# A change to a kernel

A Trainium2 kernel in raw Bass. Each change is traced through the code before it is run; then its result is given, and at the end why.

## The inputs

From the reference program:

~~~python
D_MODEL = 1024
BATCH = 1
SEQ = 512
DEPTH = 2
N_EVEN = (DEPTH + 1) // 2
N_ODD = DEPTH // 2
Q_BLOCK = 128
RMS_EPS = 1e-6
NEG_INF = -1e30
FOX_HEADS = 8
FOX_HEAD_DIM = 64
FOX_WIDTH = FOX_HEADS * FOX_HEAD_DIM
FORGET_BIAS_MEAN = 3.0
MLA_HEADS = 8
MLA_NOPE_DIM = 64
MLA_ROPE_DIM = 32
MLA_V_DIM = 64
MLA_Q_RANK = 384
MLA_KV_RANK = 256
ROPE_THETA = 10000.0
EVEN_IN_WIDTH = 3 * FOX_WIDTH + FOX_HEADS + MLA_Q_RANK + MLA_KV_RANK + MLA_ROPE_DIM
EVEN_MIX_WIDTH = FOX_WIDTH + MLA_HEADS * MLA_V_DIM
DIFF_HEADS = 8
DIFF_HEAD_DIM = 64
DIFF_V_DIM = 2 * DIFF_HEAD_DIM
ODD_IN_WIDTH = 4 * DIFF_HEADS * DIFF_HEAD_DIM + DIFF_HEADS * DIFF_V_DIM
ODD_MIX_WIDTH = DIFF_HEADS * DIFF_V_DIM
D_FF = 2816
CONV_WIDTH = 3
DEPTH_2 = 1
N_MIXERS = 2
DN_HEAD_DIM = 128
DN_HEADS = D_MODEL // DN_HEAD_DIM
DN_WIDTH = DN_HEADS * DN_HEAD_DIM
DN_CONV = 4
DN_CHUNK = 64
DN_IN = 4 * DN_WIDTH + 2 * DN_HEADS
SWA_HEAD_DIM = 64
SWA_HEADS = D_MODEL // SWA_HEAD_DIM
WINDOW = 128
def setup_inputs(seed=0):
    out = dict(first_inputs(seed))
    for name, value in second_inputs(seed + 1).items():
        if name != "x":
            out[name + "_2"] = value
    return out
def setup_inputs(seed=0):
    import zlib
    import numpy as np
    out = dict(_drawn_inputs(seed))
    spreads = {}
    factors = {'odd_lambda_k1': 2.72,
     'ffn_conv_b': 3.096,
     'norm_mix_2': 6.371,
     'norm_mlp_2': 18.443,
     'norm_final_2': 8.071,
     'dn_norm_w_2': 23.086}
    for name, (base, spread) in spreads.items():
        noise = np.random.default_rng([zlib.crc32(name.encode()), seed]).standard_normal(out[name].shape)
        drawn = base * np.exp(spread * noise) if base else spread * noise
        out[name] = jnp.asarray(drawn.astype(out[name].dtype))
    for name, factor in factors.items():
        out[name] = (out[name] * factor).astype(out[name].dtype)
    return out
~~~

## The kernel

This version passes the check below. Parts that the changes do not touch are left out, as marked.

~~~python
from contextlib import ExitStack
import numpy as np
import concourse.bass as bass
import concourse.mybir as mybir
F32 = mybir.dt.float32
F32R = mybir.dt.float32r
LOG_EXP = "natural_log_exp_and_others"
ACT = mybir.ActivationFunctionType
ALU = mybir.AluOpType
AX = mybir.AxisListType
P = 128
SEQ, DM = 512, 1024
KT = DM // P
TT = SEQ // P
H = 8
# ... lines 16 to 72 left out
    def tick(self, name, event=None, by=1):
        s = self.sem(name)
        self.count[name] += by
        if event is not None:
            assert self.open is not None or self.again or event not in self.found, event
            self.found.setdefault(event, (name, self.count[name], 0))
            if self.open is not None:
                self.open.append((event, self.count[name]))
        return s, by
    def at(self, event, i=None):
        if self.known is None:
            return self.sem("first_build"), 1
        name, value, stride = self.known[event]
        if i is None:
            return self.sem(name), value
        return self.sem(name), i * stride + value
# ... lines 89 to 99 left out
        before, self.open = dict(self.count), []
# ... lines 101 to 110 left out
def build(nc, dram, known):
    ctx = ExitStack()
    with ctx:
        ev = Events(nc, ctx, known)
        tick, at = ev.tick, ev.at
        sem = ev.sem
        place = [((nc.sbuf_base + 63) // 64) * 64]
        def sb(name, shape, dt=F32, where=None):
            size = 4 * int(np.prod(shape[1:]))
            if where is None:
                where = place[0]
                place[0] += size
            assert where + size <= nc.sbuf_usable_end, (name, where + size - nc.sbuf_usable_end)
            return nc.alloc_sbuf_tensor_at(name, shape, dt, offset=where)
        x = sb("x", [P, KT, SEQ])
        h_at = place[0]
        hH = sb("hH", [P, KT, SEQ], F32R)
        hL = sb("hL", [P, KT, SEQ], F32R)
        raw = [sb(f"raw{s}", [P, SLOT]) for s in range(2)]
        wH = [sb(f"wH{s}", [P, SLOT], F32R) for s in range(2)]
        wL = [sb(f"wL{s}", [P, SLOT], F32R) for s in range(2)]
        y_at = place[0]
        y = sb("y", [P, KT, SEQ])
        const = sb("const", [P, 768])
        vec = sb("vec", [P, NVEC])
        sq_at = place[0]
        sq = sb("sq", [P, 2, SEQ])
        ss = sb("ss", [P, SEQ])
        dg = sb("dg", [P, TT, P])
        small = sb("small", [P, 64])
        stat = sb("stat", [P, 64])
        base = place[0]
        ident, ones, window = const[:, 0:P], const[:, P:2 * P], const[:, 2 * P:]
        eps = small[:, 60:61]
        rinv = dg[:].rearrange("p t n -> p (t n)")
        wide_sums = ("ffn_pre0", "ffn_pre1", "mix2", "mlp2")
        def stage(items):
            place[0] = base
            return [sb(*it) for it in items]
        xin, = stage([("xin", [P, TT, DM])])
        xout = sb("xout", [P, TT, DM], F32, base + 4 * 2 * MLP_GROUP * SEQ)
        cqH, cqL, misc, rope, prob, qF, kF, vF, cB, vM = stage([
            ("cqH", [P, 5, SEQ], F32R), ("cqL", [P, 5, SEQ], F32R), ("misc", [P, SEQ]), ("rope", [P, 2, SEQ]), ("prob", [P, 2, 1280]),
            ("qF", [P, 4, SEQ]), ("kF", [P, 4, SEQ]), ("vF", [P, TT, 512]), ("cB", [P, 2, 2, SEQ]), ("vM", [P, TT, 512])])
        cq_at, qF_at = base + 4 * 5 * SEQ, base + 4 * (13 * SEQ + 2 * 1280)
        cqRaw = sb("cqRaw", [P, 5, SEQ], F32, cq_at)
        foxH, foxL = sb("foxH", [P, 4, SEQ], F32R, qF_at), sb("foxL", [P, 4, SEQ], F32R, qF_at + 4 * 4 * SEQ)
        gate_rows = sb("gate_rows", [P, SEQ], F32, qF_at + 4 * 16 * SEQ)
        rank_inverse = sb("rank_inverse", [P, 2, SEQ], F32, qF_at + 4 * 18 * SEQ)
        qM, kM = sb("qM", [P, H, SEQ], F32, h_at), sb("kM", [P, H, SEQ], F32, h_at + 4 * H * SEQ)
        mH, mL, ft = stage([("mH", [P, MLP_GROUP, SEQ], F32R), ("mL", [P, MLP_GROUP, SEQ], F32R), ("ft", [P, 8, SEQ])])
        vO, dist, probO, lamt, dH, dL, qk = stage([
            ("vO", [P, TT, DM]), ("dist", [P, SEQ]), ("probO", [P, 2, 2, 1280]), ("lamt", [P, 128]),
            ("dH", [P, H, SEQ], F32R), ("dL", [P, H, SEQ], F32R), ("qk", [P, 2, 2, SEQ])])
        qkv, S, dconst, tok, lt, dec, attnBlk, kTok = stage([
            ("qkv", [P, 24, SEQ]), ("S", [P, H, P]), ("dconst", [P, 784]), ("tok", [P, 24, 32]),
            ("lt", [P, SEQ]), ("dec", [P, SEQ]), ("attnBlk", [P, 2, 8, P]), ("kTok", [P, 2, 8, P])])
# ... lines 168 to 174 stand in the diff
        wbaH, wbaL = sb("wbaH", [P, P], F32R, kTok_at + 4 * (P + SEQ)), sb("wbaL", [P, P], F32R, kTok_at + 4 * (2 * P + SEQ))
        oH, oL = sb("oH", [P, KT, SEQ], F32R, base), sb("oL", [P, KT, SEQ], F32R, base + 4 * 16 * SEQ)
        wide_at = {"ffn0_up0": (10752, 18944), "ffn1_up0": (10752, 18944), "odd_in": (59456, 20480), "dn_qkv": (59456, 20480)}
        wide = {name: [sb(f"{name}_second{f}", [P, SLOT], F32R, base + at_) for f, at_ in enumerate(ats)] for name, ats in wide_at.items()}
        late_half = {name: [sb(f"{name}_late{f}", [P, SLOT // 2], F32R, base + at_) for f, at_ in enumerate((67648, 28672))]
                     for name in ("odd_in", "dn_qkv")}
        xT = ss
# ... lines 182 to 188 stand in the diff
        gates_raw, gates_abs, gates_log = (tok[:, m:m + 2, :].rearrange("p a b -> p (a b)").rearrange("p (k n) -> p k n", k=8)
                                       for m in (12, 14, 16))
        coef, q_floor, o_sums, o_inv = tok[:, 19, 0:8], tok[:, 20, :], tok[:, 21, :], tok[:, 22, :]
        PT = y[:].rearrange("p (a j) n -> p a j n", a=2)
        bank = [ctx.enter_context(nc.psum_tensor(f"bank{b}", [P, 512], F32)) for b in range(8)]
        w_in = [sem(f"weights_loaded{s}") for s in range(2)]
        w_hi, w_split = sem("weights_hi"), sem("weights_split")
        mm_done, evac = sem("tile_done"), sem("tile_evacuated")
        block = ctx.enter_context(nc.Block())
        def v(name, k=0, n=1):
            return vec[:, VEC[name] + k:VEC[name] + k + n]
        def vr(name, i, n=1):
            return vec[:, bass.ds(i + VEC[name], n)]
        def ptile(buf, u, e, i):
            o = P * (i * (i + 1) // 2)
            return buf[:, u % 2, e, o:o + P * (i + 1)]
        def pair_tile(e, i):
            o = P * (i * (i + 1) // 2)
            return prob[:, e, o:o + P * (i + 1)]
        def half(e):
            return slice(64 * e, 64 * e + 64)
        def head(u, e):
            return slice(64 * (2 * u + e), 64 * (2 * u + e) + 64)
        def pair_slot(m):
            g, n = m // 4, m % 4
# ... lines 214 to 228 left out
        def part(a):
            return slice(64 * a, 64 * a + 64)
        def token_half(f):
            return slice(256 * f, 256 * f + 256)
        def chunk(n):
            return slice(64 * n, 64 * n + 64)
        def blocks(ap):
            return ap.rearrange("p (n i) -> p n i", n=8)
        def over_free(cols):
            return cols.unsqueeze(2).to_broadcast([P, 8, 64])
        def over_chunks(m):
            return m.unsqueeze(1).to_broadcast([P, 8, 64])
# ... lines 241 to 303 left out
        def diff_tiles(t, delay):
            return [(h, i) for h in range(H) for i in reversed(range(TT)) if diff_slot(h, i) + delay == t]
        def value_tiles(t):
            return [(h, i) for h in range(H) for i in reversed(range(TT)) if value_slot(h, i) == t]
        def heads_at(t, delay):
            return [h for h in range(H) if value_slot(h, 0) + delay == t]
# ... lines 310 to 319 left out
        def _(sp):
            def load(name, n, j, s):
                w = WIDTH[name]
                sp.dma_start(raw[s][:, 0:w].unsqueeze(1),
                             dram[name].rearrange("u p c -> p u c")[:, bass.ds(j, 1), :]).then_inc(w_in[s], 16)
            def first_weights(j):
                cols = slice(*PIECES[j])
                ins = sp.dma_start(raw[0][:, cols], dram["even_in"][0, :, cols])
# ... lines 328 to 331 left out
            def features(k):
                sp.dma_start(x[:, k, :], dram["x"][:, k, :]).then_inc(*tick(f"loaded_x{k}", f"in.x{k}", 16))
            sp.dma_start(vec[:, 0:8], dram["vec"][:, 0:8]).then_inc(*tick("loaded_gain", "in.gain", 16))
# ... lines 335 to 343 left out
            sp.dma_start(raw[1][:, 0:SLOT // 2], dram["even_in"][1, :, 0:SLOT // 2]).then_inc(*tick("second_loaded", "in.second", 16))
            sp.dma_start(raw[1][:, SLOT // 2:], dram["even_in"][1, :, SLOT // 2:]).then_inc(w_in[1], 16)
            sp.dma_start(const[:], dram["const"]).then_inc(*tick("loaded_const", "in.const", 16))
            sp.dma_start(vec[:, 8:], dram["vec"][:, 8:]).then_inc(*tick("loaded_vec", "in.vec", 16))
# ... lines 348 to 371 left out
            for t in range(3):
                for half in range(2):
                    sp.wait_ge(*at(f"out.copied{t}.{half}"))
                sp.dma_start(dram["out"][t * P:(t + 1) * P, :], xout[:, t, :]).then_inc(*tick(f"stored{t}", f"out.stored{t}", 16))
# ... lines 376 to 378 left out
        def _(pe):
            mm = nc.tensor.matmul
            def three(out, w, xv, first, last, swap=False, joined=False):
                (a, b), (c, d) = (xv, w) if swap else (w, xv)
                mm(out, a, c, start=first, stop=False, skip_group_check=joined)
                mm(out, a, d, start=False, stop=False, skip_group_check=joined)
                return mm(out, b, c, start=False, stop=last, skip_group_check=joined)
# ... lines 386 to 408 left out
            def first_two_units(tag, post, prev, name):
# ... lines 410 to 419 left out
                def high(s, k, cols):
                    for tl in range(2):
                        for part_ in w(s, k, tl):
                            mm(bank[2 * s + tl][:, cols], part_, hH[:, k, cols], start=fresh[s, tl], stop=False, skip_group_check=True)
                            fresh[s, tl] = False
                def low(s, k, cols, last=False):
                    for tl in range(2):
                        ins = mm(bank[2 * s + tl][:, cols], w(s, k, tl)[0], hL[:, k, cols], start=False, stop=last, skip_group_check=True)
# ... lines 428 to 455 left out
            def wide_sums_of_half(post, prev, f):
                cols = token_half(f)
                pe.wait_ge(*at(f"{prev}.ss6.{f}"))
                mm(bank[5 + f][:, cols], ones, ss[:, cols], start=True, stop=False, skip_group_check=True)
                pe.wait_ge(*at(f"{prev}.sq7.{f}"))
                mm(bank[5 + f][:, cols], ones, sq[:, 1, cols], start=False, stop=True, skip_group_check=True)\
                    .then_inc(*tick("sums_pe", f"{post}.sum{f}"))
            def sums_of_half(post, prev, f):
                pe.wait_ge(*at(f"{prev}.ss6.{f}"))
                for t in range(2 * f, 2 * f + 2):
                    mm(bank[7][:, t:t + 1], ss[:, t * P:(t + 1) * P], ones[:, 0:1], start=t == 2 * f, stop=False, skip_group_check=True)
                pe.wait_ge(*at(f"{prev}.sq7.{f}"))
                for t in range(2 * f, 2 * f + 2):
                    last = mm(bank[7][:, t:t + 1], sq[:, 1, t * P:(t + 1) * P], ones[:, 0:1],
# ... lines 470 to 500 left out
            def token_sums(tag, event, i=None):
                pe.wait_ge(*at(event, i))
                if tag in wide_sums:
                    mm(bank[6][:], ones, ss[:], start=True, stop=True).then_inc(*tick("sums_pe", f"{tag}.sum{KT - 1}"))
                    return
                for t in range(TT):
                    last = mm(bank[7][:, t:t + 1], ss[:, t * P:(t + 1) * P], ones[:, 0:1], start=True, stop=True)
# ... lines 508 to 572 left out
            def spread_tokens(b, col, blocks_=TT):
                for t in range(blocks_):
                    last = mm(bank[b][:, t * P:(t + 1) * P], stat[:, col + t:col + t + 1].to_broadcast([P, P]), ident,
# ... lines 576 to 597 left out
            def pair_scores(m):
# ... lines 599 to 615 left out
                for e in range(2):
                    if g < 4:
                        q, k = qF[half(e), g, i * P:n], kF[half(e), g, 0:n]
                    else:
                        rows = slice(0, (96, P)[e])
                        q, k = qM[rows, 2 * (g - 4) + e, i * P:n], kM[rows, 2 * (g - 4) + e, 0:n]
                        if e:
                            pe.wait_ge(*at(f"pair.biased{m - 1}.1"))
                    mm(bank[2 + e][:, 0:n], q, k, start=True, stop=True).then_inc(*tick("pair_pe", f"pair.scores{m}.{e}"))
            def pair_turn(m):
                i = TT - 1 - m % 4
                for e in range(2):
# ... lines 628 to 632 left out
                    for j in range(i + 1):
                        last = nc.tensor.transpose(bank[4 + e][:, j * P:(j + 1) * P], pair_tile(e, i)[:, j * P:(j + 1) * P], ident)
                    last.then_inc(*tick("pair_pe", f"pair.turned{m}.{e}"))
            def pair_values(g):
# ... lines 637 to 640 left out
                for j in range(TT):
                    for e in range(2):
                        last = mm(bank[6][half(e), j * P:], (vF if g < 4 else vM)[:, j, head(g % 4, e)], PT[:, e, j, j * P:],
                                  start=j == 0, stop=j == TT - 1, skip_group_check=True)
                last.then_inc(*tick("pair_pe", f"pair.values{g}"))
            def rank_sum(what, squares):
# ... lines 647 to 649 left out
                mm(bank[7][:], ones, squares, start=True, stop=True).then_inc(*tick("sums_pe", f"{what}.sums"))
# ... lines 651 to 664 left out
            for n in range(3):
                mm(bank[6][:], sq[:, 0, 0:P], sq[:, 0, :], start=True, stop=True)
# ... lines 667 to 773 left out
            def diff_scores(h, i):
# ... lines 775 to 781 left out
                for e in range(2):
                    last = mm(bank[2 + e][:, 0:n], qk[half(e), h % 2, 0, i * P:n], qk[half(e), h % 2, 1, 0:n], start=True, stop=True)
                last.then_inc(*tick("diff_pe", f"diff.scores{h}.{i}"))
            def diff_turn(h, i):
# ... lines 786 to 792 left out
                for j in range(i + 1):
                    last = nc.tensor.transpose(bank[4][:, j * P:(j + 1) * P], ptile(probO, h, 0, i)[:, j * P:(j + 1) * P], ident)
                last.then_inc(*tick("diff_pe", f"diff.turned{h}.{i}"))
            def diff_values(h, i):
# ... lines 797 to 801 left out
                for j in range(i + 1):
                    last = mm(bank[6 + h % 2][:, i * P:(i + 1) * P], PT[:, h % 2, j, i * P:(i + 1) * P], vO[:, j, h * P:(h + 1) * P],
                              start=j == 0, stop=j == i)
                last.then_inc(*tick("diff_pe", f"diff.values{h}.{i}"))
            def diff_back(h):
# ... lines 807 to 811 left out
                for t in range(TT):
                    last = nc.tensor.transpose(bank[5][:, t * P:(t + 1) * P], sq[:, h % 2, t * P:(t + 1) * P], ident)
# ... lines 814 to 845 left out
            for t, (u, tl, k) in enumerate(begin):
                diff_events(12 * 16 + t)
                if k == 0:
# ... lines 849 to 852 left out
                    else:
                        pe.wait_ge(*at(f"diff.biased{H - 1}.0.1"))
# ... lines 855 to 860 left out
            def squares_summed(what, p, out):
                pe.wait_ge(*at(f"dn.{what}sq{p}"))
                for n in range(8):
                    for e in range(2):
                        o = P * (n % 4) + 64 * e
                        last = mm(out[part(e), n:n + 1], sq[:, n // 4, o:o + 64], ones[:, 0:1], start=True, stop=True)
# ... lines 867 to 870 left out
            def third(tl, k):
# ... lines 872 to 875 left out
                if (tl, k) == (0, 7):
# ... lines 877 to 880 left out
                    last.then_inc(*tick("dn_gate_pe", "dn.ba_rows"))
                if (tl, k) == (1, 5):
                    pe.wait_ge(*at("dn.ba_scaled"))
                    for n in range(8):
                        for e in range(2):
                            last = mm(bank[6][part(e), 8 * n:8 * n + 8], rows16[0:16, chunk(n)], pick16[:, 8 * e:8 * e + 8],
                                      start=True, stop=True)
                    last.then_inc(*tick("dn_gate_pe", "dn.ba"))
                    squares_summed("k", 0, bank[7][:, 0:8])
            pe.wait_ge(w_split, n0 + 3)
            unit_tiles(0, KT, hH, hL, 4, within=third)
            def dense(name, u, tl, k):
                n, l = UNIT0[name] + u, 2 * u + tl
                if k == 0:
                    if tl == 0:
                        pe.wait_ge(w_split, n + 1)
                    if (name, u) == ("dn_qkv", 3):
                        pe.wait_ge(evac, t0 + tl + 1)
                    else:
                        pe.wait_ge(evac, TILE0[name] + l - 1)
                c = slice(k * 256 + tl * P, k * 256 + tl * P + P)
                last = three(bank[tl][:], (wH[n % 2][:, c], wL[n % 2][:, c]), (hH[:, k, :], hL[:, k, :]), k == 0, k == KT - 1)
                if k == KT - 1:
                    last.then_inc(mm_done, 1)
            def gates(t):
                if t == 4:
                    pe.wait_ge(*at("dn.gates"))
                    mm(bank[6][:, 64:96], prefix, tok[:, 17, :], start=True, stop=True)
                    mm(bank[6][:, 96:128], chunk_mask, tok[:, 17, :], start=True, stop=True)
                    for e in range(2):
# ... lines 911 to 919 stand in the diff
                    squares_summed("k", p, bank[4][:, 0:8])
            def grams(p, b, kind, event):
                for n in range(8):
                    for e in range(2):
                        last = mm(bank[b][part(e), chunk(n)], key(p, e, n), (key, query)[kind](p, e, n), start=True, stop=True)
                last.then_inc(*tick("dn_prep_pe", event))
            def small(b, left, right, event):
                for n in range(8):
                    for e in range(2):
                        last = mm(bank[b][part(e), chunk(n)], left[part(e), chunk(n)], right[part(e), chunk(n)], start=True, stop=True)
                last.then_inc(*tick("dn_prep_pe", event))
            def to_tokens(p, f, kind, event):
                for n in range(4):
                    last = nc.tensor.transpose(bank[4][:, n * P:(n + 1) * P], (value if kind else keys)(p, 4 * f + n), ident)
                last.then_inc(*tick("dn_prep_pe", event))
            def prep(p, t):
                if t == 0:
                    if p == 0:
                        pe.wait_ge(evac, t0 + 6)
# ... lines 939 to 945 stand in the diff
                    else:
                        pe.wait_ge(*at(f"dn.y{p - 1}.5"))
                    grams(p, 3, 0, f"dn.kk{p}")
                    if p:
                        pe.wait_ge(*at(f"dn.silu{6 * p + 3}"))
                        grams(p, 2, 1, f"dn.qk{p}")
                if t == 4 and p == 0:
                    pe.wait_ge(*at(f"dn.din{p}"))
                    pe.wait_ge(*at(f"dn.silu{6 * p + 3}"))
                    grams(p, 2, 1, f"dn.qk{p}")
                for rnd in range(1, 6):
                    if t == 4 + 4 * rnd:
                        pe.wait_ge(*at(f"dn.x{p}.{rnd - 1}"))
                        if rnd == 1:
                            squares_summed("q", p, bank[4][:, 0:8])
                            pe.wait_ge(*at(f"dn.attn{p}"))
                        small(2, lt, xT, f"dn.lx{p}.{rnd}")
                    if t == 6 + 4 * rnd:
                        pe.wait_ge(*at(f"dn.t{p}.{rnd}"))
                        small(3, dec, yT, f"dn.xx{p}.{rnd}")
                if t == 10:
                    pe.wait_ge(*at(f"dn.qs{p}"))
                    to_tokens(p, 0, 0, f"dn.k{p}.0")
                if t == 14:
                    pe.wait_ge(*at(f"dn.kt{p}.0"))
# ... lines 971 to 978 left out
            def scan_read(p, n):
                for e in range(2):
# ... lines 981 to 983 left out
                    mm(bank[5 + e][:, P * e:P * e + P], key_query(p, e, n), S[:, 2 * p + e, :], start=True, stop=True)\
                        .then_inc(*tick("scan_pe", f"scan.ws{p}.{n}.{e}"))
            def scan_solve(p, n):
# ... lines 987 to 991 left out
                mm(bank[5][:, 2 * P:3 * P], yBlk[:, p % 2, n, :], R, start=True, stop=True).then_inc(*tick("scan_pe", f"scan.v{p}.{n}"))
            def scan_write(p, n):
# ... lines 994 to 997 left out
                mm(bank[7][:, 0:2 * P], kTok[:, p % 2, n, :], vBlk[:].rearrange("p e d -> p (e d)"), start=True, stop=True)\
# ... lines 999 to 1001 left out
                mm(bank[6][:, 0:P], attnBlk[:, p % 2, n, :], vNew[:], start=True, stop=True).then_inc(*tick("scan_pe", f"scan.at{p}.{n}"))
            def head_back(p, f):
# ... lines 1004 to 1006 left out
                for n in range(4):
                    last = nc.tensor.transpose(bank[4][:, n * P:(n + 1) * P], output(p, 4 * f + n), ident)
# ... lines 1009 to 1042 left out
            def turned(t, ks):
                for kk in ks:
                    last = nc.tensor.transpose(bank[(5, 0)[t % 2] + kk // 4][:, kk % 4 * P:kk % 4 * P + P], y[:, kk, t * P:(t + 1) * P], ident)
# ... lines 1046 to 1096 left out
        def _(act):
# ... lines 1098 to 1260 left out
            def normed_out(name, down, following):
# ... lines 1262 to 1270 left out
                for l in range(6):
                    if l == 4 and down:
                        nc.scalar.preload_act_table_set(LOG_EXP)
# ... lines 1274 to 1315 left out
            nc.scalar.preload_act_table_set(LOG_EXP)
# ... lines 1317 to 1319 left out
            act.dma_start(rope[:], dram["rope"]).then_inc(*tick("loaded_rope", "in.rope", 16))
            def gate_bias(g):
# ... lines 1322 to 1325 left out
                act.dma_start(cB[:, g % 2, :, :], dram["gate_rows"][2 * g:2 * g + 2, :].unsqueeze(0).to_broadcast([P, 2, SEQ]))\
                    .then_inc(*tick(f"gate_loaded{g}", f"gate.bias{g}", 16))
            act.wait_ge(*at("gate.min"))
            gate_log = prob[0:H, 0, 0:512]
            a(gate_log, misc[0:H, :], ACT.Abs, bias=v("b_forget")[0:H, :]).then_inc(*tick("gate_act", "gate.abs"))
# ... lines 1331 to 1334 left out
            act.wait_ge(*at("gate.rows"))
            act.dma_start(dram["gate_rows"], gate_rows[0:H, :]).then_inc(*tick("gate_stored", "gate.stored", 16))
# ... lines 1337 to 1362 left out
            for t in range(34, 240):
# ... lines 1364 to 1370 left out
                if 146 <= t < 162 and t % 2 == 0:
# ... lines 1372 to 1374 left out
                    if l == 0:
                        act.wait_ge(*at("rope.key"))
                        for e in range(2):
                            rows = slice(64 * (1 - e), 64 * (1 - e) + 32)
                            act.dma_start(kM[rows, e::2, :], misc[64:96, :].unsqueeze(1).to_broadcast([32, 4, SEQ]))\
# ... lines 1380 to 1445 left out
            act.dma_start(dist[:], dram["dist"]).then_inc(*tick("loaded_dist", "in.dist", 16))
# ... lines 1447 to 1499 left out
            act.dma_start(wba[:], dram["wba"]).then_inc(*tick("loaded_wba", "in.wba", 16))
            act.dma_start(dconst[:], dram["dconst"]).then_inc(*tick("loaded_dconst", "in.dconst", 16))
# ... lines 1502 to 1505 left out
            a(identD[:], ident, ACT.Copy)
# ... lines 1507 to 1509 left out
                if l >= 2:
                    act.wait_ge(*at(f"dn.silu{l - 2}"))
                a(y[:, l % 2, :], y[:, 2 + l % 2, :], ACT.Copy, scale=conv_col(3, l)).then_inc(*tick("dn_conv_act", f"dn.tap3.{l}"))
            def silu(l):
                act.wait_ge(*at(f"dn.tap0.{l}"))
                a(home(l), blocks(y[:, l % 2, :]), ACT.Silu).then_inc(*tick("dn_conv_act", f"dn.silu{l}"))
            def silu_z(l):
                evacuated("dn_z", l)
                a(z_tile(l), z_tile(l), ACT.Silu).then_inc(*tick("dn_z_act", f"dn.silu_z{l}"))
            def squares_of(what, p, kind, *clear):
                act.wait_ge(*at(f"dn.silu{6 * p + 2 * kind + 1}"))
                for event in clear:
                    act.wait_ge(*at(event))
                a(sq[:].rearrange("p a (n e i) -> p (a n) e i", n=4, e=2), quarters(p)[:, :, 1:3] if kind == 0 else quarters(p)[:, :, 0:4:3],
                  ACT.Square).then_inc(*tick("dn_sq_act", f"dn.{what}sq{p}"))
            def key_norm(p):
                act.wait_ge(*at(f"dn.ksum{p}"))
                a(lnss[:, p, :], bank[4][:, 0:8] if p else bank[7][:, 0:8], ACT.Ln, bias=eps)\
                    .then_inc(*tick("dn_scalar_act", f"dn.lnss{p}"))
            def key_exponents(p):
                act.wait_ge(*at(f"dn.exponents{p}"))
                for e in range(2):
                    last = a(key_size[part(1 - e), 8 * p:8 * p + 8], lnss[part(e), p, :], ACT.Exp, scale=0.5)
                last.then_inc(*tick("dn_scalar_act", f"dn.size{p}"))
                a(expo[:, p, 1, :], expo[:, p, 1, :], ACT.Exp).then_inc(*tick("dn_scalar_act", f"dn.expo{p}"))
# ... lines 1535 to 1540 stand in the diff
                act.wait_ge(*at("dn.expabs"))
                a(gates_abs, gates_abs, ACT.Ln, bias=1.0).then_inc(*tick("dn_gate_act", "dn.ln"))
            def gates(t):
                if t == 5:
                    act.wait_ge(*at("dn.base"))
                    for e in range(2):
                        last = a(gl[:, e::2, :], bank[6][:, 256 + 32 * e:288 + 32 * e].rearrange("p (q n) -> p q n", q=4), ACT.Exp)
                    last.then_inc(*tick("dn_gate_act", "dn.totals"))
                    a(tok[:, 2, :], tok[:, 1, :], ACT.Exp).then_inc(*tick("dn_gate_act", "dn.egc"))
# ... lines 1550 to 1556 stand in the diff
                else:
                    act.wait_ge(*at(f"dn.din{p - 1}"))
                for e in range(2):
# ... lines 1560 to 1568 stand in the diff
                        act.wait_ge(*at(f"dn.k{p}.{f}"))
                        a(kTok[:, p % 2, 4 * f:4 * f + 4, :], bank[4][:].rearrange("p (n d) -> p n d", n=4), ACT.Copy)\
                            .then_inc(*tick("dn_prep_act", f"dn.kt{p}.{f}"))
            def scan(p, n):
                if n == 0:
                    act.wait_ge(*at(f"dn.expo{p}"))
                act.wait_ge(*at(f"scan.v{p}.{n}"))
                for e in range(2):
                    last = a(vBlk[part(e), e, :], bank[5][part(e), 2 * P:3 * P], ACT.Copy, scale=expo[part(e), p, 1, n:n + 1])
                last.then_inc(*tick("scan_act", f"scan.vd{p}.{n}"))
                a(vNew[:], bank[5][:, 2 * P:3 * P], ACT.Copy).then_inc(*tick("scan_act", f"scan.vn{p}.{n}"))
            def scan_read(p, n):
                act.wait_ge(*at(f"scan.ws{p}.{n}.1"))
                for e in range(2):
                    rows = part(e)
                    a(output(p, n)[rows, :], bank[5 + e][rows, P * e:P * e + P], ACT.Copy, scale=tok[rows, 2, 8 * p + n:8 * p + n + 1])\
                        .then_inc(*tick("scan_act", f"scan.read{p}.{n}.{e}"))
            def o_squared(p, f):
                act.wait_ge(*at(f"scan.o{p}.{4 * f + 3}"))
                act.wait_ge(*at(f"dn.os2.{f}" if p == 3 else f"dn.qsum{p + 1}" if f == 0 else f"dn.ksum{p + 2}" if p < 2 else "dn.qsum3"))
                a(sq[:, f, :].rearrange("p (n d) -> p n d", n=4), outputs(p, f), ACT.Square).then_inc(*tick("dn_sq_act", f"dn.osq{p}.{f}"))
            def head_hi(p, f):
                act.wait_ge(*at(f"dn.gated{p}.{f}"))
                a(o_half(oH, p, f), z_half(p, f), ACT.Copy).then_inc(*tick("dn_back_act", f"dn.hi{p}.{f}"))
            hi_early("dn_qkv", 3)
            for l in (0, 1):
                tap3(l)
            for l in (0, 1):
                silu(l)
            squares_of("k", 0, 0)
            for l in (2, 3):
                tap3(l)
            silu(2)
            softplus()
            key_norm(0)
            tap3(4)
            silu(3)
            for t in range(208 + len(out_begin)):
                for p, n in scans_at(t, 0):
                    scan_read(p, n)
# ... lines 1609 to 1615 stand in the diff
                        gate_rows_in(p)
                for p in range(4):
                    prep(p, t - prep_slot(p))
                for l in range(4, 24):
                    if t == conv_slot(l) + 1 and l > 4:
                        tap3(l)
                    if t == conv_slot(l) + (8 if l > 4 else 14):
                        silu(l)
                for l in range(8):
# ... lines 1625 to 1633 stand in the diff
                for p, f in halves_at(t, squared_at):
                    o_squared(p, f)
                for cols, _, slot, (p, f) in roots:
                    if t == slot:
                        act.wait_ge(*at(f"dn.var{p}.{f}"))
                        nc.scalar.preload_act_table_set(LOG_EXP)
                        a(o_inv[:, cols], o_inv[:, cols], ACT.Ln, scale=1.0 / P).then_inc(*tick("dn_scalar_act", f"dn.log{p}.{f}"))
                        act.wait_ge(*at(f"dn.log{p}.{f}"))
                        a(o_inv[:, cols], o_inv[:, cols], ACT.Exp, scale=-0.5).then_inc(*tick("dn_scalar_act", f"dn.inverse{p}.{f}"))
                for p, f in halves_at(t - 2, back_at):
                    head_hi(p, f)
                if (t % 16 in (3, 5) and t < 208) or t in (209, 211):
                    u, f = t // 16 + 4, (t % 16 // 5 if t < 208 else t // 211)
                    hi_early(*(("dn_qkv", u) if u < 12 else ("dn_z", u - 12) if u < 16 else ("dn_out", u - 16)), f=f)
                if t == 219:
                    act.wait_ge(*at("dn_out.first_half"))
                    hi_half(UNIT0["dn_out"] + 2, 0)
            for i in ev.loop(act, 2, peel=2):
                for a_ in range(4):
                    if i * 4 + a_ == 0:
                        act.wait_ge(mm_done, TILE0["dn_out"] + 2)
                        hi_half(UNIT0["dn_out"] + 2, 1)
                    if i * 4 + a_ == 1:
                        hi_early("dn_out", 3)
                    if i * 4 + a_ == 6:
                        hi_early("dn_out", 4)
# ... lines 1660 to 1708 left out
            act.dma_start(dram["out"][3 * P:4 * P, :], xout[:, 3, :]).then_inc(*tick("stored3", "out.stored3", 16))
        @block.vector
        def _(dve):
# ... lines 1712 to 1938 left out
            def even_evict(l):
# ... lines 1940 to 1942 left out
                if value_unit("even_in", u):
                    c = 256 * (u // 7)
                    ins = tt(vF[:, 2 * tl:2 * tl + 2, c:c + 256], b[:].rearrange("p (t n) -> p t n", t=2),
                             stat[:, 56 + 2 * tl:58 + 2 * tl].unsqueeze(2).to_broadcast([P, 2, 256]), ALU.mult)
# ... lines 1947 to 1993 left out
            gate_log, gate_z, gate_one = (prob[0:H, c // 2, 512 * (c % 2):512 * (c % 2) + 512] for c in range(3))
            dve.wait_ge(evac, 1)
            nc.vector.memset(gate_one, 1.0)
            chain(ts(gate_z, misc[0:H, :], v("b_forget")[0:H, :], 0.0, ALU.add, ALU.min), "gate_dve", "gate.min")
# ... lines 1998 to 2002 left out
            ts(gate_rows[0:H, :], gate_log, -1.0, None, ALU.mult).then_inc(*tick("gate_dve", "gate.rows"))
# ... lines 2004 to 2093 left out
            def odd_evict(l):
# ... lines 2095 to 2097 left out
                if u % 3 == 2:
                    c = 256 * (u // 3)
                    tt(vO[:, 2 * tl:2 * tl + 2, c:c + 256], b[:].rearrange("p (t n) -> p t n", t=2),
                       stat[:, 56 + 2 * tl:58 + 2 * tl].unsqueeze(2).to_broadcast([P, 2, 256]), ALU.mult).then_inc(evac, 1)
# ... lines 2102 to 2127 left out
            def over_tiles(cols):
                return cols.unsqueeze(2).to_broadcast([P, TT, P])
# ... lines 2130 to 2186 left out
            tt(wbaL[:], wba[:], wbaH[:].bitcast(F32), ALU.subtract).then_inc(*tick("dn_gate_dve", "dn.wba"))
# ... lines 2188 to 2208 left out
                stt(y[:, l % 2, d:], y[:, 2 + l % 2, 0:SEQ - d], conv_col(n, l), y[:, l % 2, d:],
                    ALU.mult, ALU.add).then_inc(*tick("dn_conv_dve", f"dn.tap{n}.{l}"))
            def gate_inputs():
                dve.wait_ge(*at("dn.ba"))
                by8 = bank[6][:, 0:64].rearrange("p (n k) -> p k n", k=8)
                tt(gates_raw, by8, v("dt_bias", 0, 8).unsqueeze(2).to_broadcast([P, 8, 8]), ALU.add)\
                    .then_inc(*tick("dn_gate_dve", "dn.z"))
            def gate_logs():
                dve.wait_ge(*at("dn.z"))
                dve.wait_ge(*at("dn.ln"))
                chain(stt(gates_raw, gates_raw, 0.0, gates_abs, ALU.max, ALU.add), "dn_gate_dve", "dn.softplus")
                stt(gates_log, gates_raw, -1.0, coef.unsqueeze(2).to_broadcast([P, 8, 8]), ALU.mult, ALU.mult)\
                    .then_inc(*tick("dn_gate_dve", "dn.gates"))
            def gates(t):
                if t == 4:
                    dve.wait_ge(*at("dn.gates"))
                    dve.wait_ge(*at("dn.gc"))
                    chain(nc.vector.tensor_copy(tok[:, 1, :], bank[6][:, 64:96]), "dn_gate_dve", "dn.gc_copied")
                    quad = [tok[:, m, :].rearrange("p (q n) -> p q n", q=4) for m in (16, 1)]
                    chain(tt(base_k[:, :, 0, :], quad[1], quad[0], ALU.subtract), "dn_gate_dve", "dn.begun")
                    tt(base_k[:, :, 1, :], bank[6][:, 96:128].rearrange("p (q n) -> p q n", q=4), base_k[:, :, 0, :], ALU.subtract)\
                        .then_inc(*tick("dn_gate_dve", "dn.base"))
                    key_base(0)
                if t == 6:
                    dve.wait_ge(*at("dn.egc"))
# ... lines 2234 to 2242 stand in the diff
                tt(shift[:, p, :], lnss[:, p, :], base_k[:, p, 0, :], ALU.add).then_inc(*tick("dn_scalar_dve", f"dn.shift{p}"))
# ... lines 2244 to 2255 stand in the diff
                    chain(tt(blocks(yp), blocks(lt[:]), over_chunks(firsts), ALU.mult), "dn_prep_dve", f"dn.first{p}")
                    chain(tt(blocks(yp), over_chunks(eye), blocks(yp), ALU.subtract), "dn_prep_dve", f"dn.y{p}.0")
                    nc.vector.transpose(xT[:], yp).then_inc(*tick("dn_prep_dve", f"dn.x{p}.0"))
                if t == 4:
                    dve.wait_ge(*at(f"dn.qk{p}"))
                    for e in range(2):
                        last = tt(attnBlk[part(e), p % 2, :, part(e)], blocks(bank[2][part(e), :]), blocks(dec[part(e), :]), ALU.mult)
                    last.then_inc(*tick("dn_prep_dve", f"dn.attn{p}"))
                if t == 8:
                    dve.wait_ge(*at(f"dn.qsum{p}"))
                    ts(q_floor[:, 8 * p:8 * p + 8], bank[4][:, 0:8], EPS, EPS * P * P, ALU.add, ALU.mult)\
                        .then_inc(*tick("dn_prep_dve", f"dn.qs{p}"))
                for rnd in range(1, 6):
                    if t == 4 + 4 * rnd:
                        dve.wait_ge(*at(f"dn.lx{p}.{rnd}"))
                        tt(blocks(dec[:]), blocks(bank[2][:]), over_chunks(merges[rnd - 1]), ALU.mult)\
                            .then_inc(*tick("dn_prep_dve", f"dn.t{p}.{rnd}"))
                    if t == 6 + 4 * rnd:
                        dve.wait_ge(*at(f"dn.xx{p}.{rnd}"))
                        dve.wait_ge(*at(f"dn.y{p}.{rnd - 1}"))
                        if rnd < 5:
                            chain(tt(yp, yp, bank[3][:], ALU.subtract), "dn_prep_dve", f"dn.y{p}.{rnd}")
                            nc.vector.transpose(xT[:], yp).then_inc(*tick("dn_prep_dve", f"dn.x{p}.{rnd}"))
                        else:
                            for e in range(2):
                                last = tt(yBlk[part(1 - e), p % 2, :, part(e)], blocks(yp[part(e), :]), blocks(bank[3][part(e), :]), ALU.subtract)
                            last.then_inc(*tick("dn_prep_dve", f"dn.y{p}.{rnd}"))
                for f in range(2):
                    if t == 19 + 4 * f:
                        dve.wait_ge(*at(f"dn.v{p}.{f}"))
                        dve.wait_ge(*at(f"dn.size{p}"))
                        b4 = key_size[:, 8 * p + 4 * f:8 * p + 4 * f + 4].unsqueeze(2).to_broadcast([P, 4, P])
                        tt(four_values(p, f), bank[4][:].rearrange("p (n d) -> p n d", n=4), b4,
                           ALU.mult).then_inc(*tick("dn_prep_dve", f"dn.bv{p}.{f}"))
            def scan_right(p, n):
# ... lines 2291 to 2293 left out
                for e in range(2):
                    dve.wait_ge(*at(f"scan.ws{p}.{n}.{e}"))
                    rows = part(1 - e)
                    last = stt(R[rows, :], bank[5 + e][rows, P * e:P * e + P], minus_egc[rows, p, n:n + 1], value(p, n)[rows, :], ALU.mult, ALU.add)
                last.then_inc(*tick("scan_dve", f"scan.r{p}.{n}"))
            def scan_state(p, n):
# ... lines 2300 to 2302 left out
                for e in range(2):
                    h = 2 * p + e
                    dve.wait_ge(*at(state_event(p, n, e)))
                    stt(S[:, h, :], S[:, h, :], gl[:, h, n:n + 1], bank[7][:, P * e:P * e + P], ALU.mult, ALU.add)\
# ... lines 2307 to 2315 left out
            def o_scaled(p, f):
                o = 8 * p + 4 * f
                dve.wait_ge(*at(f"dn.inverse{max(p, 1)}.{f if p == 3 else 1}"))
                tt(outputs(p, f), outputs(p, f), o_inv[:, o:o + 4].unsqueeze(2).to_broadcast([P, 4, P]), ALU.mult)\
# ... lines 2320 to 2340 left out
            tt(rows16[:], bank[7][0:16, :], rinv[0:16, :], ALU.mult).then_inc(*tick("dn_gate_dve", "dn.ba_scaled"))
# ... lines 2342 to 2455 left out
        def _(pool):
            def masked(m):
# ... lines 2458 to 2463 left out
                nc.gpsimd.tensor_tensor(block_, block_, window[:, FAR:].unsqueeze(1).to_broadcast([P, 2, P]), ALU.add)\
# ... lines 2465 to 2473 left out
            for e in range(2):
                last = nc.gpsimd.memset(yBlk[part(e), :, :, part(e)], 0.0)
# ... lines 2476 to 2480 left out
            for e in range(2):
                nc.gpsimd.memset(attnBlk[part(e), :, :, part(1 - e)], 0.0)
                last = nc.gpsimd.memset(vBlk[part(e), 1 - e, :], 0.0)
            last.then_inc(*tick("dn_zero_pool", "dn.zero"))
            for p in range(1, 4):
                pool.wait_ge(*at(f"dn.masked{p - 1}" if p > 1 else "dn.zero"))
                pool.wait_ge(*at(f"dn.rows_in{p}"))
                nc.gpsimd.tensor_tensor(blocks(gcB[:]), blocks(gcB[:]), over_chunks(maskD[:].bitcast(F32)), ALU.add)\
                    .then_inc(*tick("dn_mask_pool", f"dn.masked{p}"))
    return ev.found
def constants():
# ... lines 2492 to 2496 left out
    chunk = (i // 64) == (j // 64)
    r, c = i % 64, np.arange(64)[None, :]
    masks = [chunk & (i <= j), chunk, np.where(r <= c, 0.0, NEG), (r % 2 == 0) & (c == r + 1)]
    masks += [((r // b) % 2 == 1) & (c // b == r // b - 1) for b in (2, 4, 8, 16, 32)]
    pick = np.zeros((P, 16))
    for h in range(H):
        pick[h, 8 * (h % 2) + h // 2] = -1.0
        pick[H + h, 8 * (h % 2) + 4 + h // 2] = 1.0
# ... lines 2505 to 2515 left out
def kernel(**inputs):
# ... lines 2517 to 2528 left out
    heads, cols = np.split(a["even_w_uq"][0], H, axis=1), []
# ... lines 2530 to 2534 left out
    arrays["even_ukv"] = units(a["even_w_ukv"][0].reshape(256, H, 2, 64).transpose(0, 2, 1, 3).reshape(256, 1024), 1024)
# ... lines 2536 to 2575 left out
    forget[0:H, 0] = a["even_b_forget"][0]
# ... lines 2577 to 2581 left out
    def program(known):
        nc = bacc.Bacc("TRN2", target_bir_lowering=False, num_devices=1, dynamic_dma_scratch_size=8192)
        dram = {n: nc.dram_tensor(f"in_{n}", t.shape, F32, kind="ExternalInput").ap() for n, t in arrays.items()}
        dram["gate_rows"] = nc.dram_tensor("gate_rows", (H, SEQ), F32, kind="Internal").ap()
        dram["gc_rows"] = nc.dram_tensor("gc_rows", (32, P), F32, kind="Internal").ap()
        dram["out"] = nc.dram_tensor("out", (SEQ, DM), F32, kind="ExternalOutput").ap()
        return nc, build(nc, dram, known)
# ... lines 2589 to 2592 left out
~~~

## The check

Each version is built for the chip and then run in the instruction-level simulator with its race detector on. The run must end, and the outputs must be finite and agree with the reference within bounds. A version can fail by a data race, a semaphore race, a deadlock, NaN or inf, wrong values, a read of memory that it has not written, or a refusal by the build. The simulator fills memory that was never written with NaN and refuses most reads of bytes that still belong to an earlier tile.

## Change 1, to the kernel above

~~~diff
--- before.py
+++ after.py
@@ -168,7 +168,7 @@
         vNew, vBlk = sb("vNew", [P, P]), sb("vBlk", [P, 2, P])
         yBlk = sb("yBlk", [P, 2, 8, P], F32, y_at + 4 * 4 * SEQ)
         yT, R = window, vec[:, VEC["conv0"]:VEC["conv0"] + P]
-        rowsG, gl, gcB = sb("rowsG", [64, P]), sb("gl", [P, H, 8]), sb("gcB", [P, SEQ])
+        rowsG, gl, gcB = sb("rowsG", [32, P]), sb("gl", [P, H, 8]), sb("gcB", [P, SEQ])
         identD, maskD = sb("identD", [P, P], F32R), sb("maskD", [P, 64], F32R)
         kTok_at = base + 4 * (24 * SEQ + H * P + 784 + 24 * 32 + 6 * SEQ)
         wba, rows16 = sb("wba", [P, P], F32, kTok_at), sb("rows16", [16, SEQ], F32, kTok_at + 4 * P)
@@ -182,7 +182,7 @@
         prefix, chunk_mask, firsts, eye, pick16 = (dconst[:, 0:P], dconst[:, P:2 * P], dconst[:, 320:384], dconst[:, 704:768],
                                                    dconst[0:16, 768:784])
         merges = [dconst[:, 384 + 64 * m:448 + 64 * m] for m in range(5)]
-        key_size, gc_egc, tot = tok[:, 0, :], tok[:, 1:3, :].rearrange("p a b -> p (a b)"), tok[:, 3, :]
+        key_size, tot = tok[:, 0, :], tok[:, 3, :]
         base_k, expo = (tok[:, 4 + 3 * m:7 + 3 * m, :].rearrange("p a b -> p (a b)").rearrange("p (q k n) -> p q k n", q=4, k=3)
                         for m in range(2))
         shift, minus_egc, lnss = (tok[:, m, :].rearrange("p (q n) -> p q n", q=4) for m in (10, 11, 18))
@@ -911,9 +911,9 @@
                         last = mm(bank[6][:, 256 + 32 * e:288 + 32 * e], chunk_mask[:, 64 * e:64 * e + 1].to_broadcast([P, P]),
                                   tok[:, 17, :], start=True, stop=True)
                     last.then_inc(*tick("dn_gate_pe", "dn.gc"))
-                if t == 10:
-                    pe.wait_ge(*at("dn.egc"))
-                    nc.tensor.transpose(bank[6][0:64, P:2 * P], gc_egc, ident).then_inc(*tick("dn_gate_pe", "dn.rows_turned"))
+                if t == 7:
+                    pe.wait_ge(*at("dn.gc_copied"))
+                    nc.tensor.transpose(bank[6][0:32, P:2 * P], tok[:, 1, :], ident).then_inc(*tick("dn_gate_pe", "dn.rows_turned"))
             def key_scalars(p, t):
                 if p and t == 36:
                     pe.wait_ge(*at(f"dn.bv{p - 1}.1"))
@@ -939,7 +939,7 @@
                         pe.wait_ge(*at("dn.rows"))
                         for n in range(8):
                             for e in range(2):
-                                mm(bank[2][part(e), chunk(n)], ident[0:64, n:n + 1].to_broadcast([64, 64]), rowsG[0:64, part(e)],
+                                mm(bank[2][part(e), chunk(n)], ident[0:32, n:n + 1].to_broadcast([32, 64]), rowsG[:, part(e)],
                                    start=n == 0, stop=False, skip_group_check=True)
                         last = mm(blocks(bank[2][:]), identD[:], over_chunks(maskD[:]), start=False, stop=True, skip_group_check=True)
                         last.then_inc(*tick("dn_prep_pe", "dn.spread0"))
@@ -1535,6 +1535,7 @@
             def softplus():
                 act.wait_ge(*at("dn.z"))
                 a(gates_abs, gates_raw, ACT.Abs).then_inc(*tick("dn_gate_act", "dn.abs"))
+                nc.scalar.preload_act_table_set(LOG_EXP)
                 a(coef, v("a_log", 0, 8), ACT.Exp)
                 act.wait_ge(*at("dn.abs"))
                 a(gates_abs, gates_abs, ACT.Exp, scale=-1.0).then_inc(*tick("dn_gate_act", "dn.expabs"))
@@ -1550,7 +1551,7 @@
                     key_exponents(0)
             def gate_rows_out():
                 act.wait_ge(*at("dn.rows"))
-                act.dma_start(dram["gc_rows"], rowsG[0:32, :]).then_inc(*tick("dn_rows_stored", "dn.rows_stored", 16))
+                act.dma_start(dram["gc_rows"], rowsG[:]).then_inc(*tick("dn_rows_stored", "dn.rows_stored", 16))
             def gate_rows_in(p):
                 if p == 1:
                     act.wait_ge(*at("dn.rows_stored"))
@@ -1560,9 +1561,10 @@
                     act.dma_start(blocks(gcB[part(e), :]), dram["gc_rows"][8 * p:8 * p + 8, part(e)].unsqueeze(0).to_broadcast([64, 8, 64]))\
                         .then_inc(*tick(f"dn_rows_loaded{p}", f"dn.rows_in{p}" if e else None, 16))
             def prep(p, t):
-                if t == 1:
+                if t == (-8 if p else 1):
                     act.wait_ge(*at(f"dn.din{p}"))
                     a(dec[:], dec[:], ACT.Exp).then_inc(*tick("dn_prep_act", f"dn.dec{p}"))
+                if t == 1:
                     squares_of("q", p, 1, f"dn.ksum{p}", *([f"dn.os{p - 2}.1"] if p >= 2 else []))
                 for f in range(2):
                     if t == 11 + 4 * f:
@@ -1609,7 +1611,7 @@
                 for p, n in scans_at(t, 1):
                     scan(p, n)
                 gates(t)
-                if t == 13:
+                if t == 10:
                     gate_rows_out()
                 for p in range(1, 4):
                     if t == prep_slot(p - 1) + 8:
@@ -1625,9 +1627,10 @@
                     if t == 154 + 8 * l:
                         silu_z(l)
                 for p in range(1, 4):
-                    if t == 48 * p - 14:
+                    if t == 48 * p - 16:
                         squares_of("k", p, 0, f"dn.qsum{p - 1}", *([f"dn.os{p - 2}.0"] if p >= 2 else []))
                     if t == 48 * p - 11:
+                        nc.scalar.preload_act_table_set(LOG_EXP)
                         key_norm(p)
                     if t == 48 * p - 9:
                         key_exponents(p)
@@ -2234,9 +2237,9 @@
                     for e in range(2):
                         last = ts(tok[part(1 - e), 11, :], tok[part(e), 2, :], -1.0, None, ALU.mult)
                     last.then_inc(*tick("dn_gate_dve", "dn.minus"))
-                if t == 7:
+                if t == 8:
                     dve.wait_ge(*at("dn.rows_turned"))
-                    nc.vector.tensor_copy(rowsG[:], bank[6][0:64, P:2 * P]).then_inc(*tick("dn_gate_dve", "dn.rows"))
+                    nc.vector.tensor_copy(rowsG[:], bank[6][0:32, P:2 * P]).then_inc(*tick("dn_gate_dve", "dn.rows"))
             def key_base(p):
                 dve.wait_ge(*at(f"dn.lnss{p}"))
                 dve.wait_ge(*at("dn.base"))
@@ -2244,12 +2247,12 @@
                 tt(expo[:, p, 1, :], base_k[:, p, 1, :], lnss[:, p, :], ALU.subtract).then_inc(*tick("dn_scalar_dve", f"dn.exponents{p}"))
             def prep(p, t):
                 yp = yT
-                if t == 0:
+                if t == (-9 if p else 0):
                     dve.wait_ge(*at(f"dn.masked{p}" if p else "dn.spread0"))
                     dve.wait_ge(*at(f"dn.shift{p}"))
                     tt(blocks(dec[:]), blocks(gcB[:] if p else bank[2][:]), over_free(shift[:, p, :]), ALU.subtract)\
                         .then_inc(*tick("dn_prep_dve", f"dn.din{p}"))
-                if t == 2:
+                if t == (1 if p else 2):
                     dve.wait_ge(*at(f"dn.kk{p}"))
                     dve.wait_ge(*at(f"dn.dec{p}"))
                     chain(tt(lt[:], bank[3][:], dec[:], ALU.mult), "dn_prep_dve", f"dn.lt{p}")
~~~

### Trace

**1. The hunks in order.**
- `rowsG` goes from [64, P] to [32, P]; the byte size per partition is unchanged.
- The name `gc_egc` is removed.
- PE `gates`: the transpose moves from t=10 to t=7, waits on `dn.gc_copied` instead of `dn.egc`, and writes `bank[6][0:32, P:2P]`.
- The spread matmuls contract over 32 rows.
- Table preloads are added in `softplus` and before `key_norm(p)`.
- `gate_rows_out` stores `rowsG[:]` and moves from t=13 to t=10.
- For p>0, `din` moves to -9, the exponential of `dec` to -8 and the `lt` product to 1.
- `squares_of("k", p)` moves from 48p-14 to 48p-16.
- DVE copies `rowsG` at t=8 from 32 rows of bank 6.

**2. Shapes.** The transpose input `tok[:, 1, :]` is [128, 32], so the output is [32, 128], which matches `bank[6][0:32, P:2P]` and `rowsG`. In the spread, `ident[0:32, n:n+1]` broadcast to [32, 64] meets `rowsG[:, part(e)]`, [32, 64]. It selects row n in 0..7, which are pair 0's rows. The output stays on `part(e)` of bank 2. The DRAM tensor `gc_rows` is (32, P), so the store fits. `sb` counts `shape[1:]`, so every later address stays put. Any use of `gc_egc` in an omitted line cannot be checked; none is printed.

**3. Is the transposed data written?** DVE runs `chain(nc.vector.tensor_copy(tok[:, 1, :], bank[6][:, 64:96]), ..., "dn.gc_copied")`. PE at t=7 waits for exactly that. The former second half, `tok[:, 2, :]`, is no longer read there. The data dependency closes.

**4. Is there a cycle among the gate steps?** PE t=4 waits `dn.gates` and ticks `dn.gc`. DVE t=4 copies, then ticks `dn.base`. ACT t=5 waits `dn.base`, then ticks totals and `dn.egc`. DVE t=6 waits `dn.egc`. PE t=7 needs only DVE's first t=4 step. DVE t=8 waits `dn.rows_turned`, and ACT t=10 waits `dn.rows`. Each edge points to an earlier slot. PE `prep(0, 0)` waits `dn.rows`; `prep_slot` is left out, but the old order required it to come after PE's slot-10 transpose, so the earlier transpose cannot harm it.

**5. What else touches bank 6 around the transpose?** At t=4 PE fills columns 64:96, 96:128 and 256:320. Their readers are:
- DVE: `tensor_copy(tok[:, 1, :], bank[6][:, 64:96])`, which ends at `dn.gc_copied`;
- DVE, after that and after `dn.begun`: `tt(base_k[:, :, 1, :], bank[6][:, 96:128]...)`, which ends at `dn.base`;
- ACT t=5: `wait_ge(*at("dn.base"))`, then two exponentials reading `bank[6][:, 256 + 32 * e:288 + 32 * e]`, all 128 partitions, which end at `dn.totals`.

Before the change PE waited for `dn.egc`. ACT issues that increment after the totals, and the ScalarE queue is strict FIFO, so the wait followed `dn.base` and both readings. With `dn.gc_copied`, neither the DVE read of 96:128 nor the ACT reads of 256:320 precede the transpose through any semaphore.

**6. Does another PE wait between t=4 and t=7 restore the order?** A `dense` tile waits on `evac` only at k == 0. `hi_early` uses `t // 16 + 4` for units of two tiles with eight k steps each, so a tile starts every eight slots: t=0, then t=8. Slots 4 to 7 are k=4..7 and wait for nothing in the printed body. `key_scalars` shows only a wait for p>0 at t=36. PE `prep(0)` is not due before slot 10, by step 4. The loop body that calls these is left out, so an unseen wait cannot be ruled out, but no printed one orders `dn.totals` before the transpose.

**7. Does it matter when the columns are disjoint?** The transpose writes columns 128:256 of partitions 0..31 in bank 6, while DVE and ACT read other columns of the same bank in the same quadrant. The Trainium skill's PSUM page says that a TensorE write and a ScalarE or VectorE read on one bank and quadrant collide even at disjoint columns, and that guarding must be by bank × quadrant, not by address. ACT's own wait on `dn.base`, although its columns were ready at `dn.gc`, keeps ACT and DVE reads of this bank apart. The transpose now has no such separation from either. Three dense slots, nine matmuls, lie between in issue order; they give time and no ordering, and ACT may arrive late behind its `tap3` and `silu` work.

**8. Is `dec` free for the early `din`?** For p>0, DVE writes `dec` at -9. The last PE reader for pair p-1 is `small(3, dec, yT, "dn.xx{p-1}.5")`, and DVE waits for that event at relative t=26 before `dn.y{p-1}.5`. With pairs roughly 48 slots apart, 26 precedes 39 in DVE's order. For pair 0 this needs a start near 13 or below, and that value is unprinted. ACT then waits `din`, and DVE's `lt` product waits `dn.dec{p}` and `dn.kk{p}`. `attn` and the round products follow on DVE.

**9. `gcB` and `shift`.** `gate_rows_in(p)` waits `din{p-1}`, Pool masks, and `din{p}` waits `dn.masked{p}`. Its issue slot is `prep_slot(p-1) + 8`, well before -9. `shift` needs `key_base(p)`, after `lnss{p}` at 48p-11. The DVE slot of `key_base` is omitted; ACT's `key_exponents` at 48p-9 needs its result, which is compatible with 48p-10.

**10. The earlier k squares.** `sq` is protected by `dn.qsum{p-1}` and `dn.os{p-2}.0`, both still waited on. For p=1, silu 7 belongs to an early tile. For p=2, tile 13 ends its matmuls about slot 47, so its silu can precede 80. For p=3, tile 19 ends about 95, before 128. The slot of `os` is not printed.

**11. Table preloads.** These select `LOG_EXP` before Exp or Ln and alter no operand. The later Silu needs another set; the skill states that the back end places loads before activations that need them.

**12. Weighing.** Data values, shapes and waits for arithmetic operands hold in the printed lines. The fault met first is the slot-7 transpose into bank 6, unordered with DVE's base read and ACT's totals reads. It is a possible rather than certain overlap in time, and disjoint columns may hide it from a byte-level view. The forecast is a PSUM bank conflict, with an appreciable chance that the unseen loop body keeps it clean.

Verdict before the run: it fails with a data race (chance of passing: 47 in 100).

### Result

The version failed with a data race.

~~~text
PsumBankConflict: PSUM bank conflict (core 0): DVE READ(bank6) and the earlier PE WRITE(bank6) both use PSUM bank 6, partitions 0-31, and nothing orders them: the earlier instruction is PE instruction #6162 and engine DVE is only synchronized with PE instructions through #6152.
Prior Instruction I-6657 :  PE Matmult wait:S[dn_gate_dve]>=6 out=[dt.float32@bank6_set+128:[[512, 32], [1, 128]]] in=[dt.float32@const_59_set:[[768, 128], [1, 128]], dt.float32@tok_98_set+32:[[768, 128], [1, 32]]] start_tensor_calc=True stop_tensor_calc=True is_transpose=True tile_size=(128, 32) tile_position=(0, 0)  update:S[dn_gate_pe]++1
Current Instruction I-15629 : DVE TensorTensor wait:S[dn_gate_dve]>=7 out=[dt.float32@tok_98_set+136:[[768, 128], [24, 4], [1, 8]]] in=[dt.float32@bank6_set+96:[[512, 128], [1, 32]], dt.float32@tok_98_set+128:[[768, 128], [24, 4], [1, 8]]] op=AluOpType.subtract  update:S[dn_gate_dve]++1
~~~

## Trying a fix

Steps 5 to 7 found this. PE I-6657 is the slot-7 transpose, waiting `dn_gate_dve` >= 6 (`dn.gc_copied`); DVE I-15629 is the `base_k` subtraction reading bank 6 at +96. The repair needs this read and ACT's totals reads finished; `dn.totals` covers both.

~~~diff
--- before.py
+++ after.py
@@ -913,5 +913,5 @@
                     last.then_inc(*tick("dn_gate_pe", "dn.gc"))
                 if t == 7:
-                    pe.wait_ge(*at("dn.gc_copied"))
+                    pe.wait_ge(*at("dn.totals"))
                     nc.tensor.transpose(bank[6][0:32, P:2 * P], tok[:, 1, :], ident).then_inc(*tick("dn_gate_pe", "dn.rows_turned"))
             def key_scalars(p, t):
~~~

ACT waits for `dn.base` before its bank 6 reads and ticks `dn.totals` after them, so the transpose follows every slot-4 reader and still runs at slot 7. ACT slot 5 needs only PE's slot-4 output, so no cycle appears. The later `dn.egc` increment follows the counted one on ACT. The remaining risk is a hidden fault in the moved `din`, `dec` or squares steps, whose slots are partly left out; a pass is likelier than not. Chance of passing: 78 in 100.

The patched version passed the check.

The run confirms that bank 6 is ordered and that no hidden fault shows; it was not run on a chip. The patch cures the fault, keeping slot 7 and the 32-row transpose and giving up that transpose's overlap with DVE's `dn.base` read and ACT's totals reads. "ACT slot 5 needs only PE's slot-4 output" is false: `act.wait_ge(*at("dn.base"))` needs DVE's slot-4 steps. No other printed place needs mending.

## Why change 1 failed

The rule, from the message and the Trainium skill's PSUM page, is that two engines must be ordered per bank and quadrant, not per address. The old `at("dn.egc")` did this: ACT issues that tick after its wait on `dn.base` and after its own totals reads. A chip can be harmed: the PSUM page reports error 1004, and mostly wrong data for colliding reads, when the accesses overlap in time.

The trace in hindsight. The forecast was right, by the real cause: steps 5 and 7 decided it. The "nine matmuls" agree with #6152 and #6162 if #6152 is the `dn.gc` matmul, which is likely.

Step 4, "Each edge points to an earlier slot": `dn.gc` goes from PE slot 4 to DVE slot 4, harmless in effect. Step 9, "`gate_rows_in(p)` waits `din{p-1}`": for p = 1 it waits `dn.rows_stored`.

Step 10's slots 47 and 95 were guesses over left-out lines. `hi_early` takes unit 4 only at t=3, so unit 3 likely begins at t=0 and tiles 13 and 19 end at 63 and 111, still before 80 and 128. Steps 6, 8 and 9 also rested on unseen lines; the patched version passed with their moved steps in place.

The failing result settles, for DVE's read, the doubts on an unseen wait and on disjoint columns. The message does not name ACT's totals reads; that they too were unordered rests on the printed code.

To carry over. When a PSUM write moves earlier and its wait is replaced by an earlier event, list every other engine's access to that bank and quadrant that the old wait covered, including accesses to disjoint columns.
